# A change to a kernel

A Trainium2 kernel in Tile. Each change is traced through the code before it is run; then its result is given, and at the end why.

## The inputs

From the reference program:

~~~python
D_MODEL = 1024
BATCH = 1
SEQ = 1024
DEPTH = 1
NSA_HEADS = 8
NSA_KV_GROUPS = 2
NSA_HPG = NSA_HEADS // NSA_KV_GROUPS
NSA_HEAD_DIM = 64
N_NSA_BRANCH = 3
CMP_LEN = 32
CMP_STRIDE = 16
CMP_HIDDEN = 128
SLC_LEN = 64
SLC_TOPK = 16
WINDOW = 512
Q_BLOCK = 128
FORCE_SCORE = 1.0e4
GLA_HEADS = 4
GLA_DK = 64
GLA_DV = 128
GLA_GATE_RANK = 16
GLA_GATE_TAU = 16.0
GLA_CHUNK = 64
ROPE_THETA = 500000.0
ROPE_DIM = NSA_HEAD_DIM // 4
D_FF = (8 * D_MODEL + 3 * 256 - 1) // (3 * 256) * 256
EPS = 1e-6
NEG_INF = -1e30
NSA_Q_COLS = NSA_HEADS * NSA_HEAD_DIM
NSA_KV_COLS = N_NSA_BRANCH * 2 * NSA_KV_GROUPS * NSA_HEAD_DIM
NSA_GATE_COLS = NSA_HEADS * N_NSA_BRANCH
GLA_QK_COLS = GLA_HEADS * GLA_DK
GLA_V_COLS = GLA_HEADS * GLA_DV
MERGE_COLS = 2 * D_MODEL
IN_COLS = NSA_Q_COLS + NSA_KV_COLS + NSA_GATE_COLS + 2 * GLA_QK_COLS + 2 * GLA_V_COLS + GLA_GATE_RANK + MERGE_COLS
kernel_name = 'hybrid_nsa_gla_gated_merge_block'
_drawn_inputs = setup_inputs
def setup_inputs(seed: int = 0) -> dict:
    key = jax.random.key(seed)
    ks = jax.random.split(key, 20)
    L = DEPTH
    def nrm(k, shape, scale):
        return jax.random.normal(k, shape, jnp.float32) * scale
    flat_blk = CMP_LEN * NSA_HEAD_DIM
    return {
        'x': nrm(ks[0], (BATCH, SEQ, D_MODEL), 1.0),
        'norm_mix': 1.0 + nrm(ks[1], (L, D_MODEL), 0.02),
        'w_in': nrm(ks[2], (L, D_MODEL, IN_COLS), D_MODEL ** -0.5),
        'cmp_pe_k': nrm(ks[3], (L, CMP_LEN, NSA_HEAD_DIM), 0.1),
        'cmp_pe_v': nrm(ks[4], (L, CMP_LEN, NSA_HEAD_DIM), 0.1),
        'cmp_k_w1': nrm(ks[5], (L, flat_blk, CMP_HIDDEN), flat_blk ** -0.5),
        'cmp_k_w2': nrm(ks[6], (L, CMP_HIDDEN, NSA_HEAD_DIM), CMP_HIDDEN ** -0.5),
        'cmp_v_w1': nrm(ks[7], (L, flat_blk, CMP_HIDDEN), flat_blk ** -0.5),
        'cmp_v_w2': nrm(ks[8], (L, CMP_HIDDEN, NSA_HEAD_DIM), CMP_HIDDEN ** -0.5),
        'gla_gate_w2': nrm(ks[9], (L, GLA_GATE_RANK, GLA_QK_COLS), GLA_GATE_RANK ** -0.5),
        'gla_gate_b': nrm(ks[10], (L, GLA_QK_COLS), 0.1),
        'gla_norm': 1.0 + nrm(ks[11], (L, GLA_DV), 0.02),
        'w_up_nsa': nrm(ks[12], (L, NSA_Q_COLS, D_MODEL), NSA_Q_COLS ** -0.5),
        'w_up_gla': nrm(ks[13], (L, GLA_V_COLS, D_MODEL), GLA_V_COLS ** -0.5),
        'w_out': nrm(ks[14], (L, D_MODEL, D_MODEL), D_MODEL ** -0.5),
        'norm_ffn': 1.0 + nrm(ks[15], (L, D_MODEL), 0.02),
        'w_ffn_gate': nrm(ks[16], (L, D_MODEL, D_FF), D_MODEL ** -0.5),
        'w_ffn_up': nrm(ks[17], (L, D_MODEL, D_FF), D_MODEL ** -0.5),
        'w_ffn_down': nrm(ks[18], (L, D_FF, D_MODEL), D_FF ** -0.5),
        'norm_final': 1.0 + nrm(ks[19], (D_MODEL,), 0.02),
    }
def setup_inputs(seed=0):
    import zlib
    import numpy as np
    out = dict(_drawn_inputs(seed))
    spreads = {}
    factors = {'norm_mix': 3.578,
     'cmp_pe_k': 8.0,
     'cmp_pe_v': 20.92,
     'gla_gate_b': 3.536,
     'gla_norm': 7.603,
     'norm_ffn': 11.771,
     'norm_final': 8.021}
    for name, (base, spread) in spreads.items():
        noise = np.random.default_rng([zlib.crc32(name.encode()), seed]).standard_normal(out[name].shape)
        drawn = base * np.exp(spread * noise) if base else spread * noise
        out[name] = jnp.asarray(drawn.astype(out[name].dtype))
    for name, factor in factors.items():
        out[name] = (out[name] * factor).astype(out[name].dtype)
    return out
~~~

## The kernel

This version passes the check below. Parts that the changes do not touch are left out, as marked.

~~~python
from collections import deque
from contextlib import ExitStack
import numpy as np
import concourse.bass as bass
import concourse.tile as tile
from concourse import mybir
from concourse._compat import with_exitstack
F32 = mybir.dt.float32
F32R = mybir.dt.float32r
BF = mybir.dt.bfloat16
U8 = mybir.dt.uint8
AF = mybir.ActivationFunctionType
OP = mybir.AluOpType
AX = mybir.AxisListType.X
T, D, DFF = 1024, 1024, 2816
NK, NB, NF, NM = D // 128, T // 128, DFF // 128, D // 128
HD, HPG, NG, WIN = 64, 4, 2, 512
NCMP, CLEN, CSTRIDE = 63, 32, 16
GH, GDV = 4, 128
LEVELS = (64, 32, 16, 8, 4, 2, 1)
NLV = len(LEVELS)
EPS = 1e-6
NEG = -1e30
# ... lines 24 to 29 stand in the diff
NCONST = CMW + 320
def constants():
    c = np.zeros((128, NCONST), np.float32)
    r = np.arange(128)[:, None]
    j = np.arange(128)[None, :]
    c[:, CI:CI + 128] = r == j
# ... lines 36 to 44 left out
    late, edge = np.where(j <= r, 0.0, NEG), np.where(j > r, 0.0, NEG)
# ... lines 46 to 64 left out
class Fill:
    def __init__(self):
        self.q, self.credit = deque(), 0.0
    def add(self, items):
        self.q.extend(items)
    def run(self, ns):
        self.credit += ns
        while self.q and self.credit > 0:
            cost, fn = self.q.popleft()
# ... lines 74 to 77 left out
    def cost(self):
        return sum(c for c, _ in self.q)
    def flush(self):
        while self.q:
            self.q.popleft()[1]()
        self.credit = 0.0
# ... lines 84 to 89 left out
class Plan:
    def __init__(self, brs, fill, unit):
        self.fill, self.unit = fill, unit
# ... lines 93 to 98 left out
        self.prep = deque()
# ... lines 100 to 112 left out
        self.prep = deque((g, i, n - k) for g, i, k in self.prep)
# ... lines 114 to 116 left out
    def prepare(self):
        u = self.prep.popleft()[:2]
        self.unit(*u)
        t = self.on("D", self.t, 600.0)
        t = self.on("P", t, 2300.0)
        t = self.on("A", t + COPIED, 600.0)
        self.known[u] = self.on("P", t, 1300.0)
    def score_at(self):
        if not self.scores:
            return None
        b, fn, n = self.scores[0]
# ... lines 128 to 130 left out
        held = 0 if b.br == 0 else 1
# ... lines 132 to 134 left out
    def score(self):
        b, fn, n = self.scores.popleft()
        fn()
        w = 64 if b.br == 0 else 128 * b.nkb
        if b.br == 0:
            cost = 540.0
        else:
            cost = n * 2 * max(107.0, w / 2.4)
# ... lines 143 to 152 left out
        b.ready = max(b.ready or 0.0, t + LAT)
# ... lines 154 to 161 left out
    def turn(self):
        b, fn, n, last = self.turns.popleft()
# ... lines 164 to 173 left out
    def value_at(self):
        if not self.pend:
            return None
        t, _, _, b, _ = self.pend[0]
        return max(t, self.o) if b.br == 0 and b.j == 0 else t
    def value(self):
        _, later, n, b, last = self.pend.popleft()
# ... lines 181 to 205 left out
def layer_kernel(ctx, tc, a, outT):
    nc = tc.nc
    V, S, P, PE, SP = nc.vector, nc.scalar, nc.gpsimd, nc.tensor, nc.sync
    cst = ctx.enter_context(tc.tile_pool(name="cst", bufs=1))
    edge = ctx.enter_context(tc.tile_pool(name="edge", bufs=1, side="right"))
    edge.tile([128, 120], F32, name="edge")
    dr = ctx.enter_context(tc.tile_pool(name="dr", bufs=1, space=bass.MemoryType.DRAM))
    wpool = tc.alloc_tile_pool(name="wp", bufs=1)
# ... lines 214 to 218 left out
    def psum(nm, **tags):
        if "open" in banks:
            banks["open"].close()
        banks["open"] = ExitStack()
        banks["pool"] = banks["open"].enter_context(
            tc.tile_pool(name=nm, bufs=1, space=bass.MemoryType.PSUM, reuse_waits="tile"))
        banks["tags"] = tags
    def bank(tag, n=512):
        return banks["pool"].tile([128, n], F32, name=tag, bufs=banks["tags"][tag])
    ctx.callback(lambda: banks["open"].close())
    ctx.enter_context(tc.manual_schedule(engines={mybir.EngineType.PE}))
# ... lines 230 to 233 left out
    def ps_o():
        return bank("o")
    def ps_d():
        return bank("d")
    def ps_m():
        return bank("m")
    psum("pp1", m=2, t=3, o=2, d=1)
    def big(nm, dt=F32, shape=(1024,)):
        return sb.tile([128, *shape], dt, name=nm, tag="c", bufs=NBIG)
    def prob(nm, dt=F32, shape=(1024,)):
        return sb.tile([128, *shape], dt, name=nm, tag="p", bufs=4)
    def row(nm, dt=F32, shape=(1024,)):
        return rows.tile([128, *shape], dt, name=nm, tag="h", bufs=2 * NK)
    def mid(nm, dt=F32, shape=(512,)):
        return cur["pool"].tile([128, *shape], dt, name=nm, tag=cur["tag"], bufs=cur["bufs"])
    def small(nm, dt=F32, shape=(256,)):
        return sb.tile([128, *shape], dt, name=nm, tag="e", bufs=NSMALL)
    def tiny(nm, n, bufs=2):
        return sb.tile([128, n], F32, name=nm, bufs=bufs)
    def f(ap):
        return ap.bitcast(F32)
    def hs(hf):
        return slice(512 * hf, 512 * (hf + 1))
    def bs(b):
        return slice(128 * b, 128 * (b + 1))
# ... lines 259 to 262 left out
    onesr = cst.tile([128, 128], F32R, name="onesr")
# ... lines 264 to 267 left out
    gains = cst.tile([128, 3, NK], F32, name="gains")
# ... lines 269 to 284 left out
    def part(src, wh, wl, eng=None, wf=None, dma=SP.dma_start):
        n = src.shape[1]
        wf = (wpool.tile([128, 512], F32, name="wf", bufs=3) if wf is None else wf)[:, :n]
# ... lines 288 to 290 left out
    def raw_half(src, o, dma=SP.dma_start):
        n = min(4, src.shape[1] - o)
        wf = wpool.tile([128, 512], F32, name="wf", bufs=3)[:, :128 * n]
# ... lines 294 to 296 left out
        wh = wpool.tile([128, 4, 128], F32R, name="wh", bufs=3)
        wl = wpool.tile([128, 4, 128], F32R, name="wl", bufs=3)
# ... lines 299 to 302 left out
    def half_weights(src, o, dma=SP.dma_start):
        return half_parts(*raw_half(src, o, dma))
    def three(ps, wh, wl, xh, xl, first, last):
        PE.matmul(ps, wh, xh, start=first, stop=False)
        PE.matmul(ps, wh, xl, start=False, stop=False)
        PE.matmul(ps, wl, xh, start=False, stop=last)
    def dense(jobs, two=True, per=1, ready=None):
        w, out = dict(ready or {}), []
        todo = deque((n, o) for n, job in enumerate(jobs) for o in range(0, job[0].shape[1], 4) if (n, o) not in w)
        raw = deque()
# ... lines 313 to 316 left out
        def load():
            if not raw:
                fetch()
            if raw:
                at, t = raw.popleft()
                w[at] = half_parts(*t)
            fetch()
# ... lines 324 to 338 left out
    def products(getw, bank, xh, xl, w0, evac, fine=False):
# ... lines 340 to 360 left out
    def rms_root(st, n, denom, r, tmp=None):
        v, q = [t[:, :n] for t in tmp or (tiny("nv", 32), tiny("nq", 32))]
        S.activation(q, st[:, :n], AF.Ln, scale=1.0 / denom, bias=eps)
        V.tensor_scalar(v, st[:, :n], -0.5 / denom, -0.5 * EPS, op0=OP.mult, op1=OP.add)
        S.activation(q, q, AF.Exp, scale=-0.5)
        V.tensor_mul(v, v, q)
        V.tensor_mul(v, v, q)
        V.scalar_tensor_tensor(r, v, 1.5, q, op0=OP.add, op1=OP.mult)
# ... lines 369 to 389 left out
    def log_sigmoid(out, z, before=None):
# ... lines 391 to 393 left out
        S.activation(out, out, AF.Exp, scale=-1.0)
        S.activation(out, out, AF.Ln, bias=1.0)
        V.scalar_tensor_tensor(out, z, 0.0, out, op0=OP.min, op1=OP.subtract)
# ... lines 397 to 408 left out
    rbc = cst.tile([128, 1024], F32, name="rbc")
    rtok = mcst.tile([128, NB], F32, name="rtok")
    ssq = big("ssq")
    def load(dst, src, fn=None):
        tc.keep_in_program_order(fn() if fn else SP.dma_start(dst, src))
# ... lines 414 to 416 left out
        xf, wf = big("xf"), mid("ws")[:, :384]
        th, tl = row("hh", F32R), row("hl", F32R)
        wh, wl = wh2[:, k % 2, :384], wl2[:, k % 2, :384]
# ... lines 420 to 447 left out
    first = {(0, o): half_weights(a["w_t"][3], o, load) for o in (0, 4)}
# ... lines 449 to 452 left out
    def scaled(dst, ps, hf, s=None):
# ... lines 454 to 462 left out
        wh, wl = w0[k]
        for hf in range(2):
# ... lines 465 to 473 left out
    for hf in range(2):
# ... lines 475 to 487 left out
    def proj(evac, bank=ps_m, fine=False):
        def make(getw):
            out = []
            for hf in range(2):
                out += products(getw, bank, hhf[hf], hlf[hf], 0,
                                lambda p, hf=hf: evac(p, hf), fine)
            return out
        return make
    fill = Fill()
# ... lines 497 to 527 left out
            def fn():
                if g == 0:
                    d["ph"] = ps_m()
                dst = d["ph"][0:63, bs(g)]
                for j in range(16):
                    PE.matmul(dst, d["s"][g][:, 2 * j:2 * j + 993:16], d["w1"][j // 8][:, j % 8, :],
                              start=g + j == 0, stop=False)
                if g == 1:
                    for h in range(NG):
                        PE.matmul(d["ph"][0:63, bs(h)], ones[:, 0:63], d["b"], start=False, stop=h == NG - 1)
                    x, sg = d["h"], d["e"] = small("hx"), small("hs")
                    V.tensor_copy(x[0:63], d["ph"][0:63, :256])
                    log_sigmoid(sg[0:63], x[0:63])
                    S.activation(sg[0:63], sg[0:63], AF.Exp)
                    V.tensor_mul(x[0:63], x[0:63], sg[0:63])
# ... lines 543 to 595 left out
        def load(k):
            if k % per == 0:
                t["w"] = big("th", F32R), big("tl", F32R)
            o = (k % per) * ncol
            wh, wl = [w[:, o:o + ncol] for w in t["w"]]
            part(src[:, k, :], wh, wl, wf=mid("wt") if ncol > NA else None)
            parts.append((wh, wl))
        return [(0.0, lambda k=k: [load(k), load(k + 1)]) for k in range(0, NK, 2)], parts
    def token_proj(parts, ncol, evac, after={}):
# ... lines 605 to 614 left out
    j0, h0, t0, s0 = compress_job(0)
    j1, h1, t1, s1 = compress_job(1)
    lb, wb = token_weights(a["w_b"], 512, 2)
    work = dense([(a["w_t"][3], proj(lambda p, hf: scaled(kg[hf][:, 1, :], p, hf))), j0, key_job(0), j1, key_job(1)], ready=first)
# ... lines 619 to 628 left out
        src = ps[:, :256].rearrange("p (a d) -> p a d", a=4)
        S.activation(hi, src, AF.Copy, scale=rt)
        V.scalar_tensor_tensor(lo, src, rt, f(hi), op0=OP.mult, op1=OP.subtract)
# ... lines 632 to 634 left out
        S.activation(t, ps, AF.Copy, scale=rt)
# ... lines 636 to 643 left out
        ps = ps_t()
# ... lines 645 to 650 left out
        ps = ps_d()
# ... lines 652 to 670 left out
        ps = ps_o()
# ... lines 672 to 713 left out
        ps = ps_t()
        for j in range(2):
            PE.matmul(ps[:, 256 * j:256 * (j + 1)], d["k"][:, j, :], QZ[c % 2][:, :, j, :], start=True, stop=True)
        V.tensor_mul(d["at"].rearrange("p j o t -> p (j o) t"), ps.rearrange("p (m t) -> p m t", m=GH),
                     ident[:, None, :].to_broadcast([128, GH, 128]))
# ... lines 719 to 721 left out
        ps = ps_t()
# ... lines 723 to 744 left out
        ps = ps_o()
# ... lines 746 to 751 left out
        ps = ps_o()
# ... lines 753 to 760 left out
    after = {2: [lambda: turn_rank(0)], 3: [lambda: decay(0)], 4: [lambda: turn_rank(1)],
             5: [lambda: decay(1), lambda: gla_prep(0)]}
    token_proj(wa, NA, evac_a, after)
    gate = gz
    S.activation(gate, gz, AF.Exp, scale=-1.0)
    V.tensor_scalar(gate, gate, 1.0, None, op0=OP.add)
# ... lines 767 to 796 left out
    def gate_job(j, bank=ps_m, fine=False):
        def evac(p, hf):
            t = mid("zt")
            V.tensor_mul(t, p, rbc[:, hs(hf)])
            SP.dma_start(zd[j, :, hs(hf)], t)
# ... lines 802 to 807 left out
    for cost in gla_stream():
# ... lines 809 to 813 left out
        def evac(p, hf):
            t, e = TZ[h, hf][:, 1, :], mid("ze")
            V.tensor_mul(t, p, rbc[:, hs(hf)])
            log_sigmoid(e, t)
            S.activation(e, e, AF.Exp)
            P.tensor_tensor(t, t, e, OP.mult)
            gated_in.add((h, hf))
        return a["w_t"][12 + h], proj(evac)
    def squares(h, hf):
        tz, sq = prob("tz", shape=(2, 512)), mid("sq")
        TZ[h, hf] = tz
        SP.dma_start(tz[:, 0, :], obd[:, h, hs(hf)])
        qh, ql = mid("qh", F32R), mid("ql", F32R)
        S.activation(sq, tz[:, 0, :], AF.Square)
        S.activation(qh, sq, AF.Copy)
        P.tensor_tensor(ql, sq, f(qh), OP.subtract)
        return tz, qh, ql
    fill.add(dense([r_job(0), r_job(1), r_job(2), query_job(1, 0), r_job(3), query_job(1, 1)]))
    pieces = [(h, hf) for h in range(GH) for hf in range(2)]
    ahead = [squares(*pieces[0])]
    for n, (h, hf) in enumerate(pieces):
        if n + 1 < len(pieces):
            ahead.append(squares(*pieces[n + 1]))
        while (h, hf) not in gated_in:
# ... lines 838 to 840 left out
        ps = ps_t()
        for i, t in enumerate(parts):
            PE.matmul(ps, meanr, t, start=i == 0, stop=i == 1)
        nv, nq = mid("nv"), mid("nq")
        S.activation(nq, ps, AF.Ln, scale=-1.0, bias=eps)
        S.activation(nq, nq, AF.Exp, scale=-0.5)
        S.activation(nv, nq, AF.Square, scale=float(np.sqrt(0.5)))
        V.scalar_tensor_tensor(nv, ps, EPS, nv, op0=OP.subtract, op1=OP.mult)
        V.scalar_tensor_tensor(nq, nv, 1.5, nq, op0=OP.add, op1=OP.mult)
        t = tz[:, 0, :]
        V.scalar_tensor_tensor(t, t, ggain, nq, op0=OP.mult, op1=OP.mult)
# ... lines 852 to 895 left out
    class Branch:
        def __init__(self, g, i, j, br):
            self.g, self.i, self.j, self.br = g, i, j, br
            self.p = [None, None]
            if br == 0:
                self.nkb = 1
            else:
                self.k0 = 0 if br == 1 else max(0, i - 4)
                self.nkb = i + 1 - self.k0
# ... lines 905 to 928 left out
        def products(self, par, s, w, parts):
            d = UN[self.g, self.i]
            kk = ks[self.br - 1][self.g]
            for o, n in parts:
                dst = s[:, o:o + n]
                kv = kk[:, 128 * self.k0 + o:128 * self.k0 + o + n]
                PE.matmul(dst, d["qs"][par][:, 0, self.j, :], kv, start=True, stop=False)
                PE.matmul(dst, d["qs"][par][:, 1, self.j, :], kv, start=False, stop=True)
# ... lines 937 to 997 left out
        def turn(self, kb, n):
# ... lines 999 to 1003 left out
            def later():
                last = self.br == 2 and kb + n == self.nkb and self.j == 1
# ... lines 1006 to 1035 left out
    def up_job(m):
        def make(getw):
            def evac(p, hf):
                t = mid("zt")
                S.activation(t, p, AF.Copy)
                SP.dma_start(ud[m, :, hs(hf)], t)
            out = []
            for hf in range(2):
                out += products(getw, ps_fill, [t[:, hs(hf)] for t in obh], [t[:, hs(hf)] for t in obl], 0,
                                lambda p, hf=hf: evac(p, hf), True)
            return out
        return a["w_up"][m][:, 0:4, :], make
    early = {}
    fill.add([(0.0, lambda hf=hf: load_ob(hf, 0)) for hf in range(2)])
# ... lines 1050 to 1080 left out
    halves = deque((m, hf) for m in range(NM) for hf in range(2))
    def fetch():
        if halves:
            m, hf = halves.popleft()
            t = big("zz", shape=(2, 512))
            SP.dma_start(t, zd.rearrange("(a m) p t -> m p a t", a=2)[m][:, :, hs(hf)])
            if m in UP and hf == 0:
                US[m] = prob("u")
                SP.dma_start(US[m], ud[m])
            fetched[m, hf] = t, US.get(m)
    for _ in range(2):
# ... lines 1092 to 1106 stand in the diff
            for hf in range(2):
                def keep_ps(p, hf=hf):
                    ps[hf] = p
                def evac(p, hf=hf):
                    zz, u = fetched.pop((m, hf))
# ... lines 1112 to 1134 stand in the diff
    fa = tc.alloc_tile_pool(name="fa", bufs=1, reuse_waits="tile")
    cur.update(pool=fa, tag="t", bufs=23)
# ... lines 1137 to 1167 stand in the diff
    def two_parts(t):
        h, l = mid("sqh", F32R), mid("sql", F32R)
        tc.keep_in_program_order(S.activation(h, t, AF.Copy))
        tc.keep_in_program_order(P.tensor_tensor(l, t, f(h), OP.subtract))
        return h, l
    def total(st, parts, r):
        for i, t in enumerate(parts):
# ... lines 1175 to 1200 stand in the diff
                fn()
# ... lines 1202 to 1227 stand in the diff
                xh, xl = XB[x, k][:, 0, :], XB[x, k][:, 1, :]
                ps, c = self.ps[bank], slice(128 * k, 128 * k + 128)
                PE.matmul(ps, wh[:, c], xh, start=first and k == 0, stop=False, skip_group_check=not first)
                PE.matmul(ps, wh[:, c], xl, start=False, stop=False, skip_group_check=not first)
                PE.matmul(ps, wl[:, c], xh, start=False, stop=k == MH - 1, skip_group_check=not first)
        def copy(self, nm, bank):
            t = self.s[nm] = mid("sc")
            S.activation(t, self.ps[bank], AF.Copy)
# ... lines 1236 to 1246 stand in the diff
                self.done(self.p, "11", s.pop("1"), None)
            elif what == "copy3A":
                P.tensor_tensor(s["3"], s["3"], s.pop("5"), OP.add)
                self.done(self.p, "22", s.pop("3"), None)
            elif what == "12":
                V.tensor_add(s["2"], ps.pop("C"), s["2"])
                self.done(self.p, "12", s.pop("2"), None)
            elif what == "21":
                self.done(self.p, "21", None, ps.pop("A"))
# ... lines 1256 to 1280 stand in the diff
            t = g
        V.tensor_mul(t, g, t if ps is None else ps)
        U[blk] = t
        d, dma = actd[p], (S if p == NP - 1 else SP).dma_start
        if blk in ("11", "21", "22"):
            dma(d[dict([("11", 0), ("21", 1), ("22", 5)])[blk]], t)
        if "11" in U and "12" in U:
            t1 = U["T1"] = mid("t1")
            V.tensor_sub(t1, U["12"], U.pop("11"))
            dma(d[3], t1)
        if "22" in U and "T1" in U and "T2" not in U:
            t2 = U["T2"] = mid("t2")
            V.tensor_sub(t2, U["22"], U["T1"])
            dma(d[2], t2)
        if "22" in U and "12" in U:
            t3 = U.pop("12")
            P.tensor_tensor(t3, U.pop("22"), t3, OP.subtract)
            dma(d[4], t3)
        if "21" in U and "T2" in U:
            t4 = mid("t4")
            P.tensor_tensor(t4, U.pop("21"), U["T2"], OP.subtract)
            dma(d[6], t4)
            U.clear()
# ... lines 1304 to 1385 stand in the diff
    def first_sum(c):
        st = begun_sums[0, c.start] = ps_m()[:, :c.stop - c.start]
        PE.matmul(st, minus, sums[0][0][:, c], start=True, stop=False)
    minus = fa.tile([128, 128], F32, name="minus", tag="minus", bufs=1)
    V.tensor_scalar(minus, ones, -1.0, None, op0=OP.mult)
    sums = [[], []]
    H = [slice(0, 320), slice(320, 512)]
    def plus(blk, mp, ps, c=slice(0, 512)):
        xv = x1[blk, mp][:, c]
        V.tensor_add(xv, xv, ps[:, c])
    def square(blk, mp, n, add=True, c=slice(0, 512)):
        sq = mid("sq")
        S.activation(sq[:, c], x1[blk, mp][:, c], AF.Square)
        if add and sums[n]:
            V.tensor_add(sums[n][0], sums[n][0], sq)
        else:
            sums[n].append(sq)
    def store(blk, mp, hf, c=slice(0, 512), late=False):
        m = mp + (MH if blk[0] == "2" else 0)
        xv, at = x1[blk, mp][:, c], slice(512 * hf + c.start, 512 * hf + c.stop)
# ... lines 1406 to 1412 stand in the diff
            t = wd[nm, p] = room if (nm, p) == ("21", 0) else fb.tile([128, 512], F32, name="wd", tag="wd" + nm, bufs=NP)
            SP.dma_start(t, a["w_down"][p][int(nm[1]) - 1][int(nm[0]) - 1])
        return wd[nm, p]
# ... lines 1416 to 1430 stand in the diff
            return w12
        if n == 2:
            s2 = load_wd("11", p)
            V.tensor_sub(s2, wd["21", p], s2)
        if n == 4:
            s3 = wd.pop(("21", p))
            V.tensor_sub(wd["11", p], w12, wd["11", p])
# ... lines 1438 to 1441 left out
        V.tensor_sub(t, wd["22", p], wd["11", p])
    def both_halves(p, eng):
        wh, wl = split_w[p] = [fb.tile([128, 512], F32R, name="wd", tag="wd" + nm, bufs=NP) for nm in ("21", "11")]
        split(weight(6, p), wh, wl, eng)
    kept = {}
# ... lines 1447 to 1453 stand in the diff
        xh, xl = x[:, 0, :], x[:, 1, :]
        if h is None:
            wh = wpool.tile([128, 512], F32R, name="wh", bufs=3)
            wl = wpool.tile([128, 512], F32R, name="wl", bufs=3)
            split(weight(n, p), wh, wl, P)
        else:
            if p not in split_w:
                both_halves(p, P)
            wh, wl = split_w[p]
            kept[p] = xh, xl
        split(ar, xh, xl, V)
        return (wh, wl, xh, xl) if h is None else (wh, wl, xh[:, H[0]], xl[:, H[0]])
# ... lines 1466 to 1479 left out
        v, q = [fa.tile([128, 512], F32, name="nv", tag="ws", bufs=4)[:, :w] for _ in range(2)]
        S.activation(q, st, AF.Ln, scale=-1.0 / D, bias=eps)
        S.activation(q, q, AF.Exp, scale=-0.5)
        S.activation(v, q, AF.Square, scale=float(np.sqrt(0.5 / D)))
        V.scalar_tensor_tensor(v, st, D * EPS, v, op0=OP.subtract, op1=OP.mult)
        V.scalar_tensor_tensor(rbc[:, 512 * n + c.start:512 * n + c.stop], v, 1.5, q, op0=OP.add, op1=OP.mult)
    ALL = 4
    BANK = "ABABABA"
    OUT = ("11", "11", "12", "22", "22", "12", "21")
    todo = [(n, p) for n in range(7) for p in range(NP if n < 6 else ALL)]
    todo += [(6, p, h) for h in range(2) for p in range(ALL, NP)]
    ready, ps = deque(), {}
    at = {}
# ... lines 1493 to 1495 left out
        for mp in range(MH):
# ... lines 1497 to 1502 left out
    def finish_half(i, h):
        for mp in range(MH):
# ... lines 1505 to 1508 left out
        for k in range(2 * MH):
            late = h == 0 and k > MH
            when(i + (NP - ALL + 2 if late else 5 + k // 2), store, "12"[k // MH] + "1", k % MH, 0, H[h], late)
    with tc.manual_schedule(engines={mybir.EngineType.SP}):
# ... lines 1513 to 1518 left out
        for i, (n, p, *h) in enumerate(todo):
# ... lines 1520 to 1531 left out
            wh, wl, xh, xl = ready.popleft()
# ... lines 1533 to 1540 left out
            first = n in (0, 1, 3)
# ... lines 1542 to 1588 left out
    o["w_out"] = ktile(g["w_out"][0])
# ... lines 1590 to 1608 left out
~~~

## The check

Each version is built for the chip and then run in the instruction-level simulator with its race detector on. The run must end, and the outputs must be finite and agree with the reference within bounds. A version can fail by a data race, a semaphore race, a deadlock, NaN or inf, wrong values, a read of memory that it has not written, or a refusal by the build. The simulator fills memory that was never written with NaN and refuses most reads of bytes that still belong to an earlier tile. Tile gives a tile its slot at its first write; tiles of one tag take their slots in the order in which the code first writes them, while other ready work may be reordered; a deadlock over slots is found when the kernel is built. The race detector takes semaphore waits and drains, with what follows from them, as order. Queue order serves between TensorE's matmuls and transposes, except in the row-tile case below; on another engine it does not order a compute instruction's write after an earlier compute instruction's read, whatever the distance. It also counts as data races, when nothing orders them, two engines on one PSUM bank and 32-partition quadrant, reads included; two matmuls from different row tiles of one tiling mode into one bank and quadrant; and two Pool instructions in which different Q7 cores both read or both write the same 16 partitions, the cores being counted from each operand's start partition. A wait on an engine's compute instruction covers its earlier compute instructions. Most reads of SBUF or PSUM bytes last written under another tensor's name are refused, padding included.

## Change 1, to the kernel above

~~~diff
--- before.py
+++ after.py
@@ -24,6 +24,7 @@
 ROPE_THETA, ROPE_DIM = 500000.0, 16
 NP, MH = NF // 2, NM // 2
 NA = 296
+NWR = 14
 CI, CTRI, CCMP, CMUL, CLEV = 0, 128, 256, 768, 832
 CMS = CLEV + 64 * NLV
 CMW = CMS + 512
@@ -1092,15 +1093,19 @@
         fetch()
     fill.flush()
     fetch()
-    psum("pp3", m=7, o=1)
-    mg = [[None] * NK for _ in range(2)]
+    psum("pp3", m=8)
+    mg, raw = {}, {}
     merged = []
-    def let_merged(m):
+    def let_merged():
         if merged:
-            za, hf = merged.pop()
-            t = mg[hf][m] = row("mg", F32R, (2, 512))
-            tc.keep_in_program_order(S.activation(t[:, 0, :], za, AF.Copy))
-            V.tensor_tensor(t[:, 1, :], za, f(t[:, 0, :]), OP.subtract)
+            m, hf = merged.pop()
+            r = raw[m]
+            if hf == 0:
+                t = mg[m] = row("mg", F32R, (2, 512))
+                tc.keep_in_program_order(S.activation(t[:, 0, :], r[:, 0, :], AF.Copy))
+                V.tensor_tensor(t[:, 1, :], r[:, 0, :], f(t[:, 0, :]), OP.subtract)
+            elif m < MH:
+                V.tensor_sub(r[:, 0, :], r[:, 1, :], r[:, 0, :])
     def merge_job(m):
         def make(getw):
             out, ps = [], {}
@@ -1112,23 +1117,38 @@
                     za, zb = zz[:, 0, :], zz[:, 1, :]
                     fetch()
                     tc.keep_in_program_order(S.activation(zz, zz, AF.Sigmoid))
-                    let_merged(m - (hf == 0))
+                    let_merged()
+                    if hf == 0:
+                        raw[m] = row("mr", shape=(2, 512))
                     if m in UP:
                         P.tensor_tensor(zb, u[:, hs(hf)], zb, OP.mult)
                     else:
                         V.tensor_mul(zb, ps[hf], zb)
                     V.tensor_mul(za, za, p)
-                    V.tensor_add(za, za, zb)
-                    merged.append((za, hf))
+                    V.tensor_add(raw[m][:, hf, :], za, zb)
+                    merged.append((m, hf))
                     if m == NM - 1 and hf:
                         log_exp()
-                        let_merged(m)
                 if m not in UP:
                     out += products(getw, ps_m, [t[:, hs(hf)] for t in obh], [t[:, hs(hf)] for t in obl], 0, keep_ps)
                 out += products(getw, ps_m, [t[:, hs(hf)] for t in oah], [t[:, hs(hf)] for t in oal], 0 if m in UP else 4, evac)
             return out
         return a["w_up"][m][:, 4 if m in UP else 0:, :], make
-    fill.add(dense([merge_job(m) for m in range(NM)], ready=early))
+    first_w, first_wf = {}, {}
+    def fetch_first(i):
+        first_wf[i] = wpool.tile([128, 512], F32, name="wf", bufs=3)
+        SP.dma_start(first_wf[i], a["w_out"][i][:, 0:4, :].rearrange("p a b -> p (a b)"))
+    def prep_first(i):
+        wh = wpool.tile([128, 512], F32R, name="wh", bufs=3)
+        wl = wpool.tile([128, 512], F32R, name="wl", bufs=3)
+        wf = first_wf.pop(i)
+        S.activation(wh, wf, AF.Copy)
+        P.tensor_tensor(wl, wf, f(wh), OP.subtract)
+        first_w[i] = wh, wl
+    work = dense([merge_job(m) for m in range(NM)], ready=early)
+    for n, fn, i in ((-12, fetch_first, 0), (-11, fetch_first, 1), (-8, prep_first, 0), (-6, prep_first, 1), (-5, fetch_first, 2)):
+        work.insert(len(work) + n, (0.0, lambda fn=fn, i=i: fn(i)))
+    fill.add(work)
     fill.flush()
     sb.release()
     mcst.release()
@@ -1137,31 +1157,9 @@
     x1d = [[dr.tile([128, 512], F32, name="x1d") for _ in range(NM)] for _ in range(2)]
     sacc = [None, None]
     XN = {}
-    last = []
-    def let_last():
-        while last:
-            last.pop(0)()
-    def out_job(hf, m):
-        def make(getw):
-            def evac(p):
-                xv = XN[hf, m] = mid("xn")
-                sq = mid("sacc")
-                SP.dma_start(xv, a["xT"][:, m, hs(hf)])
-                V.tensor_add(xv, p, xv)
-                def squares():
-                    tc.keep_in_program_order(S.activation(sq, xv, AF.Square))
-                    S.dma_start(x1d[hf][m], xv)
-                    if m == 0:
-                        sacc[hf] = sq
-                    else:
-                        V.tensor_add(sacc[hf], sacc[hf], sq)
-                last.append(squares)
-                if m == NM - 1:
-                    let_last()
-            out = products(getw, ps_m, [t[:, 0, :] for t in mg[hf]], [t[:, 1, :] for t in mg[hf]], 0, evac)
-            out[5:5] = [(0.0, let_last)]
-            return out
-        return a["w_out"][m], make
+    def load_x(m, hf):
+        t = XN[m, hf] = mid("xn")
+        SP.dma_start(t, a["xT"][:, m, hs(hf)])
     def split(src, th, tl, eng):
         S.activation(th, src, AF.Copy)
         eng.tensor_tensor(tl, src, f(th), OP.subtract)
@@ -1175,26 +1173,15 @@
             PE.matmul(st, onesr, t, start=i == 0, stop=i == 1)
         rms_root(st, 512, float(D), r, [mid("nv"), mid("nq")])
     XB = {}
-    def normed(hf, m):
-        t = XN[hf, m]
-        V.scalar_tensor_tensor(t, t, gains[:, 1, m:m + 1], rbc[:, hs(hf)], op0=OP.mult, op1=OP.mult)
-        return t
-    def first_block(m):
-        t = XN[0, m]
-        tc.keep_in_program_order(
-            V.scalar_tensor_tensor(t, t, gains[:, 1, m:m + 1], rbc[:, hs(0)], op0=OP.mult, op1=OP.mult))
-        b = XB["11" if m < MH else "21", m % MH] = fa.tile([128, 2, 512], F32R, name="xb", tag="xb", bufs=8)
-        tc.keep_in_program_order(S.activation(b[:, 0, :], t, AF.Copy))
-        tc.keep_in_program_order(V.tensor_tensor(b[:, 1, :], t, f(b[:, 0, :]), OP.subtract))
     class Pair:
         def __init__(self, src, p, done):
             self.src, self.p, self.done = src, p, done
-            self.w, self.ps, self.s, self.kept = {}, {}, {}, {}
+            self.w, self.ps, self.s = {}, {}, {}
         def loads(self):
             self.raw = {}
             def one(i, o):
-                t = self.raw[f"{i + 1}{o + 1}"] = fa.tile([128, 512], F32, name="wr", tag="wr", bufs=8)
-                return SP.dma_start(t, self.src[2 * self.p + i][:, 4 * o:4 * o + 4, :].rearrange("p a b -> p (a b)"))
+                t = self.raw[f"{i + 1}{o + 1}"] = fa.tile([128, 512], F32, name="wr", tag="wr", bufs=NWR)
+                SP.dma_start(t, self.src[2 * self.p + i][:, 4 - 4 * o:8 - 4 * o, :].rearrange("p a b -> p (a b)"))
             return [lambda i=i, o=o: one(i, o) for i in range(2) for o in range(2)]
         def load(self):
             for fn in self.loads():
@@ -1202,26 +1189,19 @@
         def sums(self, nm):
             r = self.raw
             if nm not in r:
-                x, y = dict(S1=("21", "22"), S2=("S1", "11"), S3=("11", "21"), S4=("12", "S2"))[nm]
+                x, y = dict(S1=("21", "22"), S2=("S1", "11"), S3=("21", "11"), S4=("12", "S2"))[nm]
                 x, y = self.sums(x), self.sums(y)
                 t = r[nm] = fa.tile([128, 512], F32, name="ws", tag="ws", bufs=4)
                 V.tensor_tensor(t, x, y, OP.add if nm == "S1" else OP.subtract)
             return r[nm]
-        def early(self, nm):
-            t = fa.tile([128, 2, 512], F32R, name="w8", tag="xT3", bufs=MH)
-            tc.keep_in_program_order(S.activation(t[:, 0, :], self.raw[nm], AF.Copy))
-            tc.keep_in_program_order(P.tensor_tensor(t[:, 1, :], self.raw[nm], f(t[:, 0, :]), OP.subtract))
-            self.kept[nm] = t[:, 0, :], t[:, 1, :]
         def prep(self, step, eng=P):
-            if self.kept:
-                return
             t = self.sums(step[0])
             wh = wpool.tile([128, 512], F32R, name="wh", bufs=3)
             wl = wpool.tile([128, 512], F32R, name="wl", bufs=3)
             split(t, wh, wl, eng)
             self.w = dict(self.w, **{step[0]: (wh, wl)})
         def product(self, nm, x, bank, first, after):
-            wh, wl = self.kept[nm] if self.kept else self.w.pop(nm)
+            wh, wl = self.w.pop(nm)
             if first:
                 self.ps[bank] = ps_m()
             for k in range(MH):
@@ -1236,11 +1216,9 @@
             let_go()
         def after(self, what):
             s, ps = self.s, self.ps
-            if self.kept or what == "21":
+            if what == "21":
                 let_go()
-            if what.startswith("="):
-                self.done(self.p, what[1:], None, ps.pop(what[1:]))
-            elif what.startswith("copy"):
+            if what.startswith("copy"):
                 self.copy(what[4], what[5])
             if what == "11":
                 V.tensor_add(s["1"], ps.pop("B"), s["1"])
@@ -1256,25 +1234,32 @@
     SEVEN = (("11", "11", "A", True, "copy1A"), ("12", "21", "B", True, "11"), ("S2", "T2", "A", False, "copy2A"),
              ("S1", "T1", "C", True, "copy5C"), ("S3", "T3", "A", False, "copy3A"), ("S4", "22", "C", False, "12"),
              ("22", "T4", "A", False, "21"))
-    EIGHT = (("11", "11", "11", True, ""), ("12", "21", "11", False, "=11"), ("21", "11", "21", True, ""),
-             ("22", "21", "21", False, "=21"), ("11", "12", "12", True, ""), ("21", "12", "22", True, ""),
-             ("12", "22", "12", False, "=12"), ("22", "22", "22", False, "=22"))
     actd = [[dr.tile([128, 512], F32, name="actd") for _ in range(7)] for _ in range(NP)]
     G, U = {}, {}
+    def columns(blk):
+        return rbc[:, hs(int(blk[1]) - 1)]
+    waiting = None
     def gated(p, blk, t, ps):
+        if waiting is not None:
+            waiting.append((gated, p, blk, t, ps))
+            return
         if t is None:
             t = mid("g")
+            V.tensor_mul(t, ps, columns(blk))
+        else:
+            V.tensor_mul(t, t, columns(blk))
         G[p, blk] = t
-        if ps is None:
-            held.append(t)
-        else:
-            S.activation(t, ps, AF.Silu)
-    held = []
+        held.append((t, columns(blk)))
+    held = deque()
     def let_go():
         while held:
-            t = held.pop()
+            t, c = held.popleft()
             tc.keep_in_program_order(S.activation(t, t, AF.Silu))
+            tc.keep_in_program_order(P.tensor_tensor(t, t, c, OP.mult))
     def raised(p, blk, t, ps):
+        if waiting is not None:
+            waiting.append((raised, p, blk, t, ps))
+            return
         let_go()
         g = G.pop((p, blk))
         if t is None:
@@ -1304,82 +1289,223 @@
     pairs = []
     for p in range(NP):
         pairs += [Pair(a["w_gate"], p, gated), Pair(a["w_upf"], p, raised)]
-    todo = [(q, s) for n in (0, 4) for q in pairs[:2] for s in EIGHT[n:n + 4]]
-    todo += [(pairs[2], s) for s in EIGHT] + [(q, s) for q in pairs[3:] for s in SEVEN]
+    EARLY = 3
+    todo = [(q, s) for q in pairs[:EARLY] for s in SEVEN[:2]]
+    todo += [(q, s) for q in pairs[:EARLY] for s in SEVEN[2:]] + [(q, s) for q in pairs[EARLY:] for s in SEVEN]
     loads = deque(pairs)
-    def first_loads():
-        out = []
-        for _ in range(2):
-            out += loads.popleft().loads()
-        return out
-    def placed(work, at):
-        for i, cost, fn in sorted(at, key=lambda x: -x[0]):
-            work.insert(i, (cost, fn))
-        return work
-    fill.add(placed(dense([out_job(0, m) for m in range(NM)], False),
-                    [(15 + 6 * n, 0.0, lambda fn=fn: load(None, None, fn)) for n, fn in enumerate(first_loads())] + [(37 + 11 * n, 0.0, lambda nm=nm: pairs[0].early(nm)) for n, nm in enumerate(("11", "12", "21", "22"))]))
-    fill.flush()
-    work = dense([out_job(1, m) for m in range(NM)], False)
-    half_sums = {}
-    fill.add(placed(work, [(11, 0.0, lambda: half_sums.update({0: two_parts(sacc[0])})),
-                           (15, 450.0, lambda: total(ps_o(), half_sums[0], rbc[:, hs(0)]))]
-                    + [(26 + 6 * m, 0.0, lambda m=m: first_block(m)) for m in range(NM)]))
-    fill.flush()
+    class Out:
+        N = (("11", "11", "A"), ("12", "21", "B"), ("S2", "T2", "A"), ("S1", "T1", "B"), ("S3", "T3", "A"),
+             ("S4", "22", "B"), ("22", "T4", "A"))
+        TO = ("11", "11", "12", "22", "22", "12", "21")
+        def __init__(self):
+            self.raw, self.w, self.x, self.ps = {}, {}, {}, {}
+            for k in range(MH):
+                self.x["11", k], self.x["21", k] = mg[k], mg[MH + k]
+                self.raw_x(k)
+        def raw_x(self, k):
+            self.x["T1", k, "r"], self.x["T3", k, "r"] = raw[k][:, 0, :], raw[k][:, 1, :]
+            self.x["T4", k, "r"], self.x["22", k, "r"] = raw[MH + k][:, 0, :], raw[MH + k][:, 1, :]
+        def load(self, nm, m):
+            t = self.raw[nm, m] = fa.tile([128, 512], F32, name="wr", tag="wr", bufs=NWR)
+            i, o = int(nm[0]) - 1, int(nm[1]) - 1
+            SP.dma_start(t, a["w_out"][MH * i + m][:, 4 * o:4 * o + 4, :].rearrange("p a b -> p (a b)"))
+        def sums(self, m, late):
+            r = self.raw
+            if not late:
+                t = r["S1", m] = r.pop(("22", m))
+                V.tensor_add(t, t, r["21", m])
+                t = r["S2", m] = fa.tile([128, 512], F32, name="ws", tag="ws", bufs=4)
+                V.tensor_sub(t, r["S1", m], r["11", m])
+            else:
+                t = r["S3", m] = r.pop(("21", m))
+                V.tensor_sub(t, r.pop(("11", m)), t)
+                t = r["S4", m] = r.pop(("12", m))
+                V.tensor_sub(t, t, r.pop(("S2", m)))
+        def prep(self, i):
+            nm, m = self.N[i // MH][0], i % MH
+            if i in first_w:
+                self.w[i] = first_w.pop(i)
+                return
+            wh = wpool.tile([128, 512], F32R, name="wh", bufs=3)
+            wl = wpool.tile([128, 512], F32R, name="wl", bufs=3)
+            split(first_wf.pop(i) if i in first_wf else self.raw[nm, m] if i < 3 * MH else self.raw.pop((nm, m)), wh, wl, P)
+            self.w[i] = wh, wl
+        def product(self, i):
+            n, m = divmod(i, MH)
+            _, nm, bank = self.N[n]
+            first = n in (0, 1, 3)
+            if first:
+                self.ps[bank, m] = ps_m()
+            ps = self.ps[bank, m]
+            wh, wl = self.w.pop(i)
+            for k in range(MH):
+                x, c = self.x[nm, k], bs(k)
+                PE.matmul(ps, wh[:, c], x[:, 0, :], start=first and k == 0, stop=False, skip_group_check=not first)
+                PE.matmul(ps, wh[:, c], x[:, 1, :], start=False, stop=False, skip_group_check=not first)
+                PE.matmul(ps, wl[:, c], x[:, 0, :], start=False, stop=k == MH - 1, skip_group_check=not first)
+        def plus(self, i):
+            n, m = divmod(i, MH)
+            to = self.TO[n]
+            t = XN[m + (MH if to[0] == "2" else 0), int(to[1]) - 1]
+            V.tensor_add(t, t, self.ps[self.N[n][2], m])
+        def sub_t2(self, k):
+            t = self.x["T2", k, "r"] = mid("t2")
+            V.tensor_sub(t, self.x["22", k, "r"], self.x["T1", k, "r"])
+        def sub_t3(self, k):
+            V.tensor_sub(self.x["T3", k, "r"], self.x["22", k, "r"], self.x["T3", k, "r"])
+        def sub_t4(self, k):
+            V.tensor_sub(self.x["T4", k, "r"], self.x["T4", k, "r"], self.x["T2", k, "r"])
+        def block(self, nm, k, eng):
+            t = self.x[nm, k] = fa.tile([128, 2, 512], F32R, name="xo", **XTAG[nm])
+            split(self.x[nm, k, "r"], t[:, 0, :], t[:, 1, :], eng)
+    XTAG = dict(T2=dict(tag="xT3", bufs=MH), T1=dict(tag="xb", bufs=8), T3=dict(tag="xb", bufs=8),
+                **{"22": dict(tag="xT3", bufs=MH)}, T4=dict(tag="xb", bufs=8))
+    def kept_sum(m, hf):
+        t = XN[m, hf]
+        sq = mid("sacc")
+        S.dma_start(x1d[hf][m], t)
+        S.activation(sq, t, AF.Square)
+        SQ[m, hf] = sq
+    SQ = {}
+    def add_sum(m, hf):
+        sq = SQ.pop((m, hf))
+        if sacc[hf] is None:
+            sacc[hf] = sq
+        else:
+            V.tensor_add(sacc[hf], sacc[hf], sq)
+    def gained(m, hf):
+        t = XN[m, hf]
+        S.activation(t, t, AF.Copy, scale=gains[:, 1, m:m + 1])
+    FROM = {"11": (1, 1), "21": (0, 1), "22": (0, 0), "12": (1, 0)}
+    def raw_row(nm, k):
+        h, hf = FROM[nm]
+        return XN[MH * h + k, hf]
+    def ffn_block(nm, k, src, eng):
+        if nm in ("T1", "T3"):
+            b = fa.tile([128, 2, 512], F32R, name="xt", tag="xb", bufs=8)
+        elif nm == "T4":
+            b = fa.tile([128, 2, 512], F32R, name="xt", tag="xT3", bufs=MH)
+        else:
+            b = row("xt", F32R, (2, 512))
+        XB[nm, k] = b
+        split(raw_row(src, k), b[:, 0, :], b[:, 1, :], eng)
+    def ffn_sub(nm, k):
+        g = gains[:, 1, MH + k:MH + k + 1]
+        r11, r12, r21, r22 = [raw_row(n, k) for n in ("11", "12", "21", "22")]
+        if nm == "T1":
+            V.scalar_tensor_tensor(r11, r12, g, r11, op0=OP.mult, op1=OP.subtract)
+        elif nm == "T3":
+            V.scalar_tensor_tensor(r12, r12, g, r22, op0=OP.mult, op1=OP.subtract)
+        elif nm == "T2":
+            V.tensor_sub(r22, r22, r11)
+        else:
+            V.tensor_sub(r21, r21, r22)
+    half_sums, roots_at = {}, {}
+    def sum_parts(hf):
+        half_sums[hf] = two_parts(sacc[hf])
+    def sum_total(hf):
+        roots_at[hf] = ps_m()
+        for i, t in enumerate(half_sums.pop(hf)):
+            PE.matmul(roots_at[hf], onesr, t, start=i == 0, stop=i == 1)
+    def sum_root(hf):
+        rms_root(roots_at.pop(hf), 512, float(D), rbc[:, hs(1 - hf)], [mid("nv"), mid("nq")])
+    waiting = []
+    def let_in():
+        nonlocal waiting
+        late, waiting = waiting, None
+        for fn, *args in late:
+            fn(*args)
+    NOUT, JOBS = 7 * MH, {}
+    def do(i, fn, *args):
+        JOBS.setdefault(i, []).append((fn, args))
+    O = Out()
+    for k in range(MH):
+        for n in range(7):
+            do(MH * n + k + 1, O.plus, MH * n + k)
+        do(k // 2, O.sub_t2, k)
+        do(2 + k, O.sub_t3, k)
+        do(2 + k, O.block, "T2", k, P)
+        do((0, 2, 7, 8)[k], O.block, "T1", k, V)
+        do(8 + k, O.block, "T3", k, P)
+        do(13 + k, O.sub_t4, k)
+        do(13 + k, O.block, "22", k, V)
+        do(17 + k, O.block, "T4", k, P)
+        do(3 + k, O.sums, k, False)
+        do(9 + k, O.sums, k, True)
+        for nm, at in (("22", 5), ("11", 17), ("21", 21)):
+            h, hf = FROM[nm]
+            m = MH * h + k
+            do(at + k + 1, kept_sum, m, hf)
+            do(at + k + 2, add_sum, m, hf)
+            do(at + k + 3, gained, m, hf)
+        do(12 + k, ffn_block, "22", k, "22", P)
+        do(21 + k, ffn_block, "11", k, "11", V)
+        do(25 + k, ffn_block, "21", k, "21", P)
+        do(26 + k, kept_sum, MH + k, 0)
+        do(26 + k, ffn_sub, "T1", k)
+        do(27 + k, add_sum, MH + k, 0)
+        do(28 + k, ffn_sub, "T3", k)
+        do(28 + k, ffn_sub, "T2", k)
+        do(29 + k, ffn_block, "T2", k, "22", P)
+        do(31 + k, ffn_block, "T1", k, "11", V)
+        do(32 + k, ffn_block, "T3", k, "12", P)
+        do(32 + k, ffn_sub, "T4", k)
+        do(34 + k, ffn_block, "T4", k, "21", V)
+    do(27, sum_parts, 1)
+    do(29, sum_total, 1)
+    do(30, sum_root, 1)
+    do(31, sum_parts, 0)
+    do(32, sum_total, 0)
+    do(33, sum_root, 0)
+    do(34, let_in)
+    for m in range(MH):
+        do(-1, load_x, m, 0)
+    LD = [("11", m) for m in range(3, MH)] + [("12", m) for m in range(MH)] + [("11", m) for m in range(3)]
+    LD += [(nm, m) for m in range(MH) for nm in ("21", "22")]
+    for n, x in enumerate(LD):
+        do(-1 if n < 5 else (n - 5) // 2, O.load, *x)
+    for m in range(MH):
+        do(4 + m, load_x, m, 1)
+        do(8 + m, load_x, MH + m, 1)
+        do(12 + m, load_x, MH + m, 0)
+        do(16 + m, O.load, "22", m)
+    parts_of = [(q, i, o) for q in pairs[:EARLY] for i, o in ((0, 0), (0, 1))]
+    first = [q.loads() for q in pairs[:EARLY]]
+    for n, fn in enumerate([first[q][j] for j0 in (0, 2) for q in range(EARLY) for j in (j0, j0 + 1)]):
+        do(20 + n, fn)
+    for _ in range(EARLY):
+        loads.popleft()
+    def prepare(i):
+        if i < NOUT:
+            O.prep(i)
+        elif i < NOUT + len(todo):
+            q, s = todo[i - NOUT]
+            if s is SEVEN[0] and i > NOUT + 2 * EARLY and loads:
+                loads.popleft().load()
+            q.prep(s, P)
+    def jobs(i):
+        for fn, args in JOBS.pop(i, ()):
+            fn(*args)
+    order = ExitStack()
+    order.enter_context(tc.manual_schedule(engines={mybir.EngineType.DVE, mybir.EngineType.Activation, mybir.EngineType.Pool}))
+    jobs(-1)
+    for i in range(2):
+        prepare(i)
+    for i in range(NOUT + len(todo)):
+        if i == NOUT + 7 * EARLY:
+            order.close()
+        if i == NOUT - 2 + 2 * EARLY:
+            loads.popleft().load()
+        if i < NOUT:
+            O.product(i)
+        else:
+            q, s = todo[i - NOUT]
+            q.product(*s)
+        prepare(i + 2)
+        if NOUT <= i < NOUT + len(todo) - 1:
+            q.after(s[4])
+        jobs(i)
     rows.release()
-    fr = tc.alloc_tile_pool(name="fr", bufs=1, side="right", reuse_waits="tile")
-    def block(nm, j, t, eng, tag=None):
-        b = XB[nm, j] = (fa if nm == "T3" else fr).tile([128, 2, 512], F32R, name="xt", tag="x" + (tag or nm), bufs=MH)
-        split(t, b[:, 0, :], b[:, 1, :], eng)
-    def second_block(m):
-        block(("12", "22")[m // MH], m % MH, XN[1, m], V, "T4" if m < MH else None)
-    def t2_block(j):
-        b11, b12, b22 = XN[0, j], XN[1, j], XN[1, MH + j]
-        V.tensor_sub(b11, b12, b11)
-        V.tensor_sub(b12, b22, b12)
-        V.tensor_sub(b22, b22, b11)
-        block("T2", j, b22, V)
-    def t1_block(j):
-        block("T1", j, XN[0, j], V)
-        V.tensor_sub(XN[0, MH + j], XN[0, MH + j], XN[1, MH + j])
-    def t3_block(j):
-        block("T3", j, XN[1, j], V)
-    def t4_block(j):
-        block("T4", j, XN[0, MH + j], V)
-    MAKE = [[] for _ in range(26)]
-    for n in range(NM):
-        MAKE[1 + 3 * n // 4] += [(lambda n: normed(1, n), n)] + [(second_block, n - 1)] * (n > 0)
-    MAKE[7].append((second_block, NM - 1))
-    for j in range(MH):
-        for i, fn, n in ((8 + 2 * j, t2_block, j),
-                         (16 + j, t1_block, j), (20 + j // 2, t3_block, j), (22 + j, t4_block, j)):
-            MAKE[i].append((fn, n))
-    def prepare(i):
-        if i < len(todo):
-            q, s = todo[i]
-            if s is SEVEN[0] and loads or i in (12, 18):
-                loads.popleft().load()
-            q.prep(s, V if 3 <= i < 26 else P)
-    ahead = deque(i for i in range(len(todo)) if not todo[i][0].kept)
-    for _ in range(3):
-        prepare(ahead.popleft())
-    order = ExitStack()
-    for i, (q, s) in enumerate(todo):
-        if i == 0:
-            order.enter_context(tc.manual_schedule(engines={mybir.EngineType.DVE}))
-        if i == 26:
-            order.close()
-        q.product(*s)
-        if not q.kept and ahead:
-            prepare(ahead.popleft())
-        if i == 0:
-            half_sums[1] = two_parts(sacc[1])
-        if i == 1:
-            total(ps_o(), half_sums[1], rbc[:, hs(1)])
-        if i < len(todo) - 1:
-            q.after(s[4])
-        for fn, j in MAKE[i] if i < len(MAKE) else ():
-            fn(j)
-    fr.release()
     fb = tc.alloc_tile_pool(name="fb", bufs=1, side="right", reuse_waits="tile")
     x1, wd, split_w = {}, {}, {}
     begun_sums = {}
@@ -1406,7 +1532,7 @@
         ins = V.scalar_tensor_tensor(xv, xv, gains[:, 2, m:m + 1], rbc[:, at], op0=OP.mult, op1=OP.mult)
         if late:
             tc.keep_in_program_order(ins)
-        (S if c.start and mp % 2 else SP).dma_start(outT[:, m, at], xv)
+        (S if c.start and mp % 2 else SP).dma_start(outT[:, m, 512 - 1024 * hf + at.start:512 - 1024 * hf + at.stop], xv)
     room = fb.tile([128, 512], F32, name="wd", tag="wd21", bufs=NP)
     def load_wd(nm, p):
         if (nm, p) not in wd:
@@ -1416,15 +1542,15 @@
     def load_x1(blk, mp):
         t = x1[blk, mp] = mid("x1")
         m, hf = mp + (MH if blk[0] == "2" else 0), int(blk[1]) - 1
-        SP.dma_start(t, x1d[hf][m])
+        SP.dma_start(t, x1d[1 - hf][m])
     def weight(n, p):
         if n == 0 and p < 3:
-            t = fa.tile([128, 512], F32, name="wr", tag="wr", bufs=8)
+            t = fa.tile([128, 512], F32, name="wr", tag="wr", bufs=NWR)
             SP.dma_start(t, a["w_down"][p][0][0])
             return t
         w = {nm: load_wd(nm, p) for nm in (("11",), ("21", "22"))[n]} if n < 2 else {}
         if n in (1, 4):
-            w12 = fa.tile([128, 512], F32, name="wr", tag="wr", bufs=8)
+            w12 = fa.tile([128, 512], F32, name="wr", tag="wr", bufs=NWR)
             SP.dma_start(w12, a["w_down"][p][1][0])
         if n == 1:
             V.tensor_add(w["21"], w["21"], w["22"])
@@ -1447,7 +1573,7 @@
     def operands(n, p, h=None):
         if h == 1:
             return *split_w[p], *[t[:, H[1]] for t in kept[p]]
-        ar = fa.tile([128, 512], F32, name="ar", tag="wr", bufs=8)
+        ar = fa.tile([128, 512], F32, name="ar", tag="wr", bufs=NWR)
         SP.dma_start(ar, actd[p][n])
         nm, tag, bufs = ("xk", "xT3", MH) if h == 0 and p < ALL + MH else ("xb", "xb", 8)
         x = fa.tile([128, 2, 512], F32R, name=nm, tag=tag, bufs=bufs)
~~~

### Trace

1. Hunks in order.
 - `NWR = 14` is new: the depth of tag "wr", formerly 8.
 - `psum("pp3", m=8)` drops bank "o".
 - `mg` and `raw` become dicts. `row("mr")` joins `row("mg")` in tag "h" (16 slots).
 - `fetch_first` and `prep_first` use wf/wh/wl of `wpool`, depth 3.
 - `out_job`, `normed`, `first_block`, EIGHT and pool `fr` go.
 - `Pair.loads` takes `4 - 4 * o:8 - 4 * o`, and S3 is reversed.
 - `gated`, `raised` and `let_go` gain `waiting` and a factor `columns(blk)`.
 - Class `Out` does seven products for w_out over "wr", "ws", "xb", "xT3", "t" and PSUM "m".
 - `JOBS` lists work per step, with DVE, Activation and Pool under `manual_schedule`.
 - `store` and `load_x1` swap the column halves. "wr" users in the last phase take `bufs=NWR`.

2. Merge. Does dropping the last `let_merged(m)` lose a piece? Each evac pops the previous entry before appending its own. Evac (0,1) pops (0,0) and makes `mg[0]`. Evac (1,0) pops (0,1) and writes `r[:, 0, :]` = half 1 − half 0. The last entry, (7,1), has hf 1 and m ≥ MH, for which nothing is done. `mg[7]` is made at evac (7,1). Nothing is lost, and "h" holds 8 + 8 = 16 tiles.

3. Algebra of `Out`. `raw[k]` holds T1 = B12 − B11 and B12; `raw[4+k]` holds B21 and B22. `sub_t2` gives B22 − T1, `sub_t3` gives B22 − B12, `sub_t4` gives B21 − T2. The sums are S1 = 21+22, S2 = S1−11, S3 = 11−21, S4 = 12−S2. Bank A runs P1, +S2·T2, +S3·T3, +22·T4; bank B holds 12·21, then S1·T1, +S4·22. `TO` sends 11, 11, 12, 22, 22, 12, 21, which is the right set of additions.

4. Algebra of the FFN. `FROM` swaps both halves, and the `loads` slice for o=0 takes features 4:8, matching block row 1 = h 1. S3 = 21−11 against T3 = B12 − B22: both signs turn, so the product stands. T1 applies `g` to the ungained `r12`, and so does T3. `sum_root(hf)` writes `hs(1 - hf)`, which `columns` reads. `store` maps hf 0 to column 512. Values agree.

5. PSUM. At most 4 A and 4 B banks are live. The second B tile of m comes at i = 12+m, and the first is read by `plus` at 5+m, so it is free. At 28 to 33 there are A0..A3 draining, up to three FFN A banks, one B and one sum bank. B0..B3 ended at step 24. Eight suffice.

6. Tag "t", 23 slots. At step 16: 16 XN, up to one T2 left, `sacc[0]` and temporaries. At 27: 16 XN, `sacc[0]`, `sacc[1]`, one pending square, sqh, sql = 21. At 30: 16, `sacc[0]`, one square, two "sc", nv, nq = 22. It fits; from 29 on `r22` tiles fall free.

7. Tag "wr", first-write order. `LD` is ("11",3); ("12",0..3); ("11",0..2); then ("21",m), ("22",m) for m = 0..3. That is 1 + 4 + 3 + 8 = 16 tiles. Five load at −1, then two per step: step 0 11_0, 11_1; step 1 11_2, 21_0; step 2 22_0, 21_1; step 3 22_1, 21_2; step 4 22_2, 21_3; step 5 22_3. Tile 14 is 22_2, tile 15 is 21_3, tile 16 is 22_3. Do two of the first fourteen end before 21_3 and 22_3 are needed?

8. When each tile ends, by its last access:
 - 11_m: `V.tensor_sub(t, r.pop(("11", m)), t)` in `sums(m, True)`, placed by `do(9 + k, O.sums, k, True)`: steps 9 to 12.
 - 21_m becomes S3 in place, last read by prep(16+m), at step 14+m.
 - 12_m becomes S4 in place, last read by prep(20+m), at step 18+m.
 - 22_m becomes S1 in place (`t = r["S1", m] = r.pop(("22", m))`), last read by prep(12+m), at step 10+m.
 The early products "11" for i = 0..2 use `first_w`/`first_wf` in wf, so they free nothing here. The product of 11_3 reads it at prep(3), but `sums(3, ...)` reads it again.

9. When the last two are needed. `do(3 + k, O.sums, k, False)` with k = 3 runs at step 6: `V.tensor_add(t, t, r["21", m])` reads 22_3 and 21_3. This is on DVE, which is in `manual_schedule(engines={DVE, Activation, Pool})`, so it stands ahead of all DVE work of step 9.

10. Could an earlier release come from another engine? The soonest non-DVE end is S1_0 at prep(12), step 10, on Activation and Pool. Both are also held in program order, and prep(11) at step 9 precedes it. prep(11) splits S2_3, which is written by `sums(3, False)`. So it cannot pass either. No other tile in "wr" exists yet: `do(16 + m, O.load, "22", m)` starts at step 16 and the FFN loads at step 20.

11. The cycle: the DMA into 21_3 needs a "wr" slot; the first slot falls free after `sums(0, True)` on DVE at step 9; DVE reaches that only after `sums(3, False)` at step 6; that waits for the DMA into 21_3. All 14 slots are held by tiles with accessors behind that point. Tile finds this when building. No timing undoes it.

12. Space, since "wr" grows by 12,288 bytes. `fa` is now 47,104 + 28,672 + 8,192 + 32,768 + 16,384 + 512 + 512 = 134,144; `rows` 65,536; `wpool` 18,432: 218,112, before `cst`. The Trainium skill's SBUF page gives about 208 KiB usable of 224 KiB, the rest being the DMA descriptor scratch. If that scratch is reserved here, the pools do not fit. Whether it is reserved is not in the printed lines, and parts of `cst` are left out, so a refusal for space stays possible rather than settled.

13. Remaining places. `let_in` at 34 replays `waiting` after both roots (30, 33). XB "T1" is finished by jobs(34), before product 35; T3 by 35, before 36; T4 by 37, before 38. Operands of Pool are all in SBUF. Whether an omitted line still asks for bank "o" cannot be seen.

14. Weighing: the slot cycle in "wr" (16 tiles live together, 14 slots, the release behind the wait on in-order DVE) follows from printed lines on every schedule. A refusal for space is the rival, resting on a reserve not shown. The forecast is a deadlock over slots, reported at build.

Verdict before the run: it deadlocks (chance of passing: 4 in 100).

### Result

The version deadlocked.

~~~text
DeadlockException: Deadlock detected!
Tile wr_9344 (needed by I-9345, InstDMACopy from kernel.py::1311) is waiting for a slot of tag 'wr' (without tag= or offset=, a tile's tag is its name) of pool 'fa' (bufs=14); all of that tag's slots are held by wr_9195, wr_9197, wr_9199, wr_9201, wr_9203, wr_9229, wr_9231, wr_9255, wr_9257, wr_9284, wr_9286, wr_9313, wr_9315, wr_9342.
If the tiles on a line above must be live at the same time, raise bufs= for their tag or give some of them another tag.
  line 1730, in kernel: with tile.TileContext(nc, schedule_with_timeline_sim=True) as tc:
~~~

## Trying a fix

Steps 7 to 11 found this. The waiting wr_9344 is 21_3, the fifteenth first write; the fourteen holders run from wr_9195 to wr_9342, which is 22_2. A repair must end two tiles before step 6: forming S3 beside S2 ends 11_m at steps 3 to 6, without enlarging the pool.

~~~diff
--- before.py
+++ after.py
@@ -1317,7 +1317,7 @@
                 t = r["S2", m] = fa.tile([128, 512], F32, name="ws", tag="ws", bufs=4)
                 V.tensor_sub(t, r["S1", m], r["11", m])
-            else:
                 t = r["S3", m] = r.pop(("21", m))
                 V.tensor_sub(t, r.pop(("11", m)), t)
+            else:
                 t = r["S4", m] = r.pop(("12", m))
                 V.tensor_sub(t, t, r.pop(("S2", m)))
~~~

11_0 and 11_1 now end at steps 3 and 4, before 21_3 and 22_3 are needed at step 6. 11_3 is split at step 1, earlier than its pop; S1 and S2 read 21_m and 11_m before S3 overwrites 21_m, so values stay. The later wr loads find slots without a cycle. No space is added. What remains is a hidden fault: the space total of step 12, bank "o" in a left-out line, or a race. Chance of passing: 62 in 100.

The patched version passed the check.

The run bears out the slot cycle in "wr"; the patched version was not run on a chip. The patch cures the fault and keeps all 14 slots. It gives up only the later place of four S3 subtractions, now DVE work of steps 3 to 6. "A repair must end two tiles before step 6" is too strong: raising `NWR` to 16, untested for space, would also break the cycle.

## Why change 1 failed

A tile whose tag has no free slot waits for the last access of an earlier one, and that access may not stand, on an engine held to program order, behind a reader of the waiting tile. The first half of the rule is in the message, the second in the code's `manual_schedule` for DVE.

Before the change, w_out went through `out_job` and the `wf`, `wh` and `wl` tiles, so its blocks took no "wr" slot. That tag's early users were the four tiles of each `Pair`.

On a chip. The build stops while the instructions are being ordered, so no program exists and nothing reaches a chip.

The trace in hindsight. The forecast before the run was right, for the right cause: steps 7 to 11, with step 11 closing the cycle on 21_3.

Step 5 is false in "At 28 to 33 there are A0..A3 draining": `O.plus` for them stands at steps 25 to 28, so only A3 is undrained at 28. Step 6 is false in "from 29 on `r22` tiles fall free": `V.tensor_sub(r21, r21, r22)` reads them at steps 32 to 35.

Step 12's space doubt rested on left-out lines. The patched version keeps the same pools and builds, which settles it, as it does step 13's doubt about bank "o".

To carry over. When a change loads more tiles of one tag than it has slots, list the tiles in first-write order, find the earliest last access among those that fill the slots, and check that it stands neither behind the first reader of the next tile on an engine held to program order, nor behind work that waits for that reader. Repeat this for each further tile: here 21_3 and 22_3 each need a release.
